# A change to a kernel

A Trainium2 kernel in raw Bass. Each change is traced through the code before it is run; then its result is given, and at the end why.

## The inputs

From the reference program:

~~~python
D_MODEL = 1024
BATCH = 1
SEQ = 512
DEPTH = 2
N_MIXERS = 2
N_LAYERS_A = (DEPTH + 1) // 2
N_LAYERS_B = DEPTH // 2
FOX_HEADS = 16
FOX_HEAD_DIM = D_MODEL // FOX_HEADS
Q_BLOCK = 128
FOX_IN = 4 * D_MODEL + FOX_HEADS
RET_HEADS = 4
RET_QK_DIM = D_MODEL // RET_HEADS
RET_V_DIM = 2 * D_MODEL // RET_HEADS
RET_CHUNK = 128
RET_IN = 2 * RET_HEADS * RET_QK_DIM + 2 * RET_HEADS * RET_V_DIM
N_GROUPS = 4
EXPERTS_PER_GROUP = 8
N_EXPERTS = N_GROUPS * EXPERTS_PER_GROUP
TOP_K = 2
EXPERT_FF = D_MODEL // 2
MOE_BLOCK = 128
EPS = 1e-6
NEG_INF = -1e30
ROPE_BASE = 10000.0
F32 = jnp.float32
GRID_W = 64
CTX_LEN = 256
ROPE_THETA = 10000.0
NORM_EPS = 1e-6
HEAD_DIM = 64
A_HEADS = 8
A_KV_HEADS = 2
A_WINDOW = 128
A_BLOCK = 128
B_HEADS = 8
B_Q_LORA = 384
B_KV_LORA = 256
B_NOPE = 64
B_ROPE = 32
B_V = 64
B_BLOCK = 128
C_HEADS = 16
C_KH = 8
C_KW = 16
A_WIDTH = A_HEADS * HEAD_DIM
A_KV_WIDTH = A_KV_HEADS * HEAD_DIM
B_WIDTH = B_HEADS * B_V
AB_MIX = A_WIDTH + B_WIDTH
def setup_inputs(seed=0):
    out = dict(first_inputs(seed))
    for name, value in second_inputs(seed + 1).items():
        if name != "x":
            out[name + "_2"] = value
    return out
def setup_inputs(seed=0):
    import zlib
    import numpy as np
    out = dict(_drawn_inputs(seed))
    spreads = {}
    factors = {'ret_gn_gain': 5.112,
     'norm_mix': 3.351,
     'router_group_b': 4.847,
     'router_expert_b': 5.041,
     'norm_final': 2.852,
     'ctx_2': 2.843,
     'ada_b_2': 7.329,
     'norm_g_2': 8.0,
     'a_sink_2': 8.0,
     'b_q_norm_g_2': 8.0,
     'b_w_uq_2': 4.763,
     'b_kv_norm_g_2': 8.0,
     'c_rpb_2': 7.887}
    for name, (base, spread) in spreads.items():
        noise = np.random.default_rng([zlib.crc32(name.encode()), seed]).standard_normal(out[name].shape)
        drawn = base * np.exp(spread * noise) if base else spread * noise
        out[name] = __import__('jax').numpy.asarray(drawn.astype(out[name].dtype))
    for name, factor in factors.items():
        out[name] = (out[name] * factor).astype(out[name].dtype)
    return out
~~~

## The kernel

This version passes the check below. Parts that the changes do not touch are left out, as marked.

~~~python
from contextlib import ExitStack
import numpy as np
import concourse.bass as bass
from concourse import mybir
F32 = mybir.dt.float32
U32 = mybir.dt.uint32
ALU = mybir.AluOpType
ACT = mybir.ActivationFunctionType
AXX = mybir.AxisListType.X
P = 128
D = 1024
KC = D // P
SEQ, CTX = 512, 256
NT, NCT = SEQ // P, CTX // P
NTA = NT + NCT
BANK = 512
EPS = 1e-6
NEG = -1e30
FOX_H, DH = 16, 64
# ... lines 20 to 28 left out
B_QK = B_NOPE + B_ROPE
# ... lines 30 to 32 left out
C_ID, C_CAUSAL, C_ANTI, C_ONES, C_BEFORE = 0, 128, 256, 384, 512
# ... lines 34 to 57 left out
        for at, fn in ((at_cos, np.cos), (at_sin, np.sin)):
# ... lines 59 to 69 left out
    at = GRID - 1 - n // 2
    wide[:, :, at:at + n] = rpb
    return np.stack([wide[:, :, GRID - 1 - q:2 * GRID - 1 - q] for q in range(GRID)], 1)
def build(nc, io):
    ctx = ExitStack()
    with ctx:
# ... lines 76 to 84 left out
        H = sb("H", [P, NT, D])
        HC = sb("HC", [P, NCT, D])
        XT = sb("XT", [P, KC, NTA * P])
# ... lines 88 to 90 left out
        modc = sb("modc", [P, 2, 24, 2])
        amod = sb("amod", [P, 2, KC, 2])
# ... lines 93 to 98 left out
        s2 = rt[:, 10, 0:64].rearrange("p (a b) -> p a b", a=4)
# ... lines 100 to 102 left out
        gates = sb("gates", [P, 2, NT])
# ... lines 104 to 111 left out
        ident = cst[:, C_ID:C_ID + P]
        ones = cst[:, C_ONES:C_ONES + P]
        def bank(i, n=BANK, p=P):
            return psum[0:p, i * BANK:i * BANK + n]
        def region(at, *shape):
            n = int(np.prod(shape))
            assert at + n <= arena_f, (at, shape)
            v = arena[:, at:at + n]
            names = "abcd"[:len(shape)]
            if len(shape) == 1:
                return v
            return v.rearrange(f"p ({' '.join(names)}) -> p {' '.join(names)}",
                               **{m: s for m, s in zip(names, shape)})
        class Count:
# ... lines 126 to 131 left out
            def then(self, eng, ins):
                self.on(ins)
                eng.wait_ge(self.sem, self.n)
        dve_step = Count("dve_step")
        act_step = Count("act_step")
        pool_step = Count("pool_step")
# ... lines 138 to 163 left out
        class Stage:
# ... lines 165 to 170 left out
            def inline(self):
                timeline.remove(self)
                return self
            def s(self, name):
                return sem(f"{self.kind or self.tag}_{name}")
            def at(self, name):
                return sum(x.totals().get(name, 0) for x in self.earlier)
            def pe(self, pe): pass
            def act(self, act): pass
            def dve(self, dve): pass
            def pool(self, pool): pass
            def sp(self, sp): pass
        class Start(Stage):
            ROWS = region(0, P)
            BIAS = region(128, P)
            ZERO = rt[:, 0:8, :].rearrange("p a b -> p (a b)")
            def act(self, act):
                act.dma_start(cst[:, :], io["consts"]).then_inc(self.s("const"), 16)
                act.dma_start(H[:, :, :], io["x"][0].rearrange("(t p) d -> p t d", p=P)).then_inc(self.s("rows"), 16)
                def vec(at, ap):
                    n = ap.shape[0]
                    act.dma_start(self.ROWS[at:at + n, :], ap).then_inc(self.s("vec"), 16)
# ... lines 193 to 204 left out
                act.dma_start(sinkb[:, :], io["a_sink_2"][0].partition_broadcast(P)).then_inc(self.s("vec"), 16)
# ... lines 206 to 209 left out
            def dve(self, dve):
                dve.memset(region(0, 2 * P), 0.0).then_inc(self.s("clear"), 1)
                dve.memset(cmod[:, :, :], 0.0)
                dve.memset(self.ZERO[:, :], 0.0).then_inc(self.s("zero"), 1)
                dve.memset(top8[:, 0, :, :], NEG)
                dve.wait_ge(self.s("turned"), 1)
                dve.tensor_copy(adab[:, :], bank(1, 48))
                dve.tensor_copy(cols[:, 0:V_FP], bank(0, V_FP)).then_inc(self.s("cols"), 1)
                dve.wait_ge(self.s("vec"), 11 * 16)
                dve.tensor_scalar(rt[:, 11, 0:8], sinkb[:, :], -1.0, None, ALU.mult)
            def pe(self, pe):
                pe.wait_ge(self.s("const"), 16)
                pe.wait_ge(self.s("vec"), 11 * 16)
                pe.wait_ge(self.s("clear"), 1)
                pe.transpose(bank(0, P), self.ROWS[:, :], ident)
                pe.transpose(bank(1, P), self.BIAS[:, :], ident).then_inc(self.s("turned"), 1)
# ... lines 226 to 241 left out
        def squares(stage, act, rows, junk):
# ... lines 243 to 246 left out
            i.then_inc(stage.s("squares"), 1)
            roots(stage, act, len(rows))
        def roots(stage, act, n):
            act.wait_ge(stage.s("inv"), stage.at("inv") + 1)
            act.activation(st[:, 2, 0:n], st[:, 1, 0:n], ACT.Sqrt).then_inc(stage.s("root"), 1)
        def inverse_roots(stage, dve, n, width):
            ms, inv, y0, y = st[:, 0, 0:n], st[:, 1, 0:n], st[:, 2, 0:n], st[:, 3, 0:n]
            dve.wait_ge(stage.s("squares"), stage.at("squares") + 1)
            dve_step.then(dve, dve.tensor_scalar(ms, ms, 1.0 / width, EPS, ALU.mult, ALU.add))
            dve.reciprocal(inv, ms).then_inc(stage.s("inv"), 1)
            dve.wait_ge(stage.s("root"), stage.at("root") + 1)
# ... lines 258 to 260 left out
            dve.tensor_tensor(y, y, y0, ALU.mult).then_inc(stage.s("rstd"), 1)
            dve.wait_ge(stage.s("rstd"), stage.at("rstd") + 1)
        def root_of(dve, ms, y, t, out):
            dve_step.then(dve, dve.tensor_scalar(y.bitcast(U32), ms.bitcast(U32), -0.5, float(0x5F3759DF), ALU.mult, ALU.add))
            for k in range(3):
                dve_step.then(dve, dve.tensor_tensor(t, ms, y, ALU.mult))
                dve_step.then(dve, dve.scalar_tensor_tensor(t, t, -0.5, y, ALU.mult, ALU.mult))
                dve_step.then(dve, dve.scalar_tensor_tensor(out if k == 2 else y, t, 1.5, y, ALU.add, ALU.mult))
        class Norm(Stage):
            kind = "norm"
            def totals(self):
                return dict(squares=1, inv=1, root=1, rstd=1, rows_a=len(range(0, self.tiles, self.side)),
                            rows_v=self.tiles - len(range(0, self.tiles, self.side)),
# ... lines 274 to 281 left out
            def act(self, act):
                squares(self, act, [self.rows[:, t, :] for t in range(self.tiles)], self.junk)
                act.wait_ge(self.s("rstd"), self.at("rstd") + 1)
                for t in range(0, self.tiles, self.side):
                    act.activation(self.scaled[:, t, :], self.rows[:, t, :], ACT.Copy, scale=st[:, 3, t:t + 1])\
                        .then_inc(self.s("rows_a"), 1)
                for c in range(0, self.chunks, self.side):
                    act.wait_ge(self.s("turned"), self.at("turned") + c + 1)
                    act.activation(self.out(c), bank(c % 8, self.tiles * P), ACT.Identity,
                                   scale=self.gain(c), bias=self.shift(c) if self.shift else 0.0)\
                        .then_inc(self.s("out_a"), 1)
            def out(self, c):
                return self.dst[:, c, self.tok0:self.tok0 + self.tiles * P]
            def dve(self, dve):
                n = self.tiles
                inverse_roots(self, dve, n, self.width)
                for t in (x for x in range(n) if x % self.side):
                    dve.tensor_scalar(self.scaled[:, t, :], self.rows[:, t, :], st[:, 3, t:t + 1], None, ALU.mult)\
                        .then_inc(self.s("rows_v"), 1)
# ... lines 301 to 306 left out
            def pe(self, pe):
                pe.wait_ge(self.s("rows_a"), self.at("rows_a") + self.totals()["rows_a"])
                if self.side > 1:
                    pe.wait_ge(self.s("rows_v"), self.at("rows_v") + self.totals()["rows_v"])
                for c in range(self.chunks):
                    for t in range(self.tiles):
                        i = pe.transpose(bank(c % 8)[:, t * P:(t + 1) * P], self.scaled[:, t, c * P:(c + 1) * P], ident)
                    i.then_inc(self.s("turned"), 1)
# ... lines 315 to 337 left out
            def pe(self, pe, first=0, last=None):
                for j in self.jobs[first:last]:
                    for a in j["after"]:
                        self.taken(pe, a)
                    for u in j["units"]:
                        Weights.wait(pe, u)
                    i = j["fill"](pe, [bank(b) for b in j["banks"]])
                    i.then_inc(self.s("filled"), 1)
# ... lines 346 to 352 left out
            def dve(self, dve):
                self.drains(dve, "v")
            def act(self, act):
                self.drains(act, "a")
# ... lines 357 to 379 left out
        def copy_out(side, dst, scale=None):
# ... lines 381 to 407 left out
        class OutProj(Stage):
# ... lines 409 to 420 left out
            def gates(self):
# ... lines 422 to 449 left out
            def dve(self, dve):
# ... lines 451 to 456 left out
                for n, (t, half) in enumerate(self.jobs()):
# ... lines 458 to 464 left out
                    if n >= 2:
                        dve.wait_ge(self.s("summed"), self.at("summed") + n - 1)
                    g = self.gate[:, int(t >= NT), half * BANK:(half + 1) * BANK]
                    dve.tensor_tensor(self.tmp[:, n % 2, :], bank(self.bank0 + n % 4), g, ALU.mult).then_inc(self.s("added"), 1)
            def pool(self, pool):
                if self.layer is None:
                    return
                for n, (t, half) in enumerate(self.jobs()):
                    dst = self.row(t)[:, half * BANK:(half + 1) * BANK]
                    pool.wait_ge(self.s("added"), self.at("added") + n + 1)
                    pool.tensor_tensor(dst, self.tmp[:, n % 2, :], dst, ALU.add).then_inc(self.s("summed"), 1)
            def act(self, act):
                for g in self.gates():
                    act.wait_ge(self.s("spread"), self.at("spread") + g + 1)
                    act.activation(self.gate[:, g, :], psum[:, 6 * BANK:8 * BANK], ACT.Copy).then_inc(self.s("gate"), 1)
        class Attend(Stage):
# ... lines 481 to 561 left out
            def act(self, act):
                for n in self.steps():
# ... lines 564 to 573 left out
                    if n < self.units:
# ... lines 575 to 582 left out
                        act.activation(self.P[:, n % 4, 0:hi - lo], self.s_at(n, lo, hi), ACT.Exp,
                                       bias=sm[:, 0, n:n + 1], accum_out=sm[:, 1, n:n + 1]).then_inc(self.s("exp"), 1)
            def before_exp(self, act, n):
                pass
            def maximum(self, dve, n):
                k, h, i = self.unit[n]
                adds = self.add(i) if self.add and not self.masks_on_pe and k == 0 else []
                for c0, c1, a in adds:
                    ins = dve.tensor_tensor(self.s_at(n, c0, c1), self.s_at(n, c0, c1), a, ALU.add)
# ... lines 592 to 594 left out
                if self.sink:
                    dve_step.then(dve, ins)
                    ins = dve.tensor_tensor(sm[:, 0, n:n + 1], sm[:, 0, n:n + 1], self.nsink[:, h:h + 1], ALU.min)
# ... lines 598 to 622 left out
        class RowNorm(Stage):
# ... lines 624 to 631 left out
            def act(self, act):
                act.dma_start(self.g, self.gain.partition_broadcast(P)).then_inc(self.s("gain"), 16)
                squares(self, act, [H[:, t, :] for t in range(NT)], region(8192, D))
                if self.out_ is not None:
                    for t in range(NT):
                        act.wait_ge(self.s("made"), self.at("made") + t + 1)
                        act.dma_start(self.out_[0, t * P:(t + 1) * P, :], self.y[:, t, :]).then_inc(self.s("stored"), 16)
                    act.wait_ge(self.s("stored"), self.at("stored") + 16 * NT)
            def dve(self, dve):
                inverse_roots(self, dve, NT, D)
                dve.wait_ge(self.s("gain"), self.at("gain") + 16)
                for t in range(NT):
                    dst = H[:, t, :] if self.out_ is None else self.y[:, t, :]
                    dve.scalar_tensor_tensor(dst, H[:, t, :], st[:, 3, t:t + 1], self.g, ALU.mult, ALU.mult)\
                        .then_inc(self.s("made"), 1)
        def slot_view(i):
            return rt[:, i, :].rearrange("p (t e) -> p t e", t=NT)
        class Route(Stage):
# ... lines 650 to 655 left out
            def load(self, pool):
# ... lines 657 to 660 left out
                pool.dma_start(rbias[:, 0:N_GROUPS], io["router_group_b"][self.l].partition_broadcast(P)).then_inc(self.s("loaded"), 16)
                pool.dma_start(rbias[:, N_GROUPS:NR], io["router_expert_b"][self.l].partition_broadcast(P)).then_inc(self.s("loaded"), 16)
            def act(self, act):
                act.wait_ge(self.s("tops"), self.at("tops") + 1)
                for t in range(NT):
                    act.activation(top8[:, 3, t, :], top8[:, 0, t, :], ACT.Exp, bias=rt[:, 9, 8 + t:9 + t],
                                   accum_out=rt[:, 9, 16 + t:17 + t])
                act.activation(rt[:, 9, 20:24], rt[:, 9, 12:16], ACT.Exp).then_inc(self.s("exps"), 1)
# ... lines 669 to 683 left out
            def dve(self, dve):
                def step(i):
                    dve_step.then(dve, i)
                G, EL, MSK, DEST, TMP, OV = top8[:, 0], slot_view(0), slot_view(1), slot_view(5), slot_view(6), slot_view(7)
# ... lines 688 to 767 left out
            def pool(self, pool):
                if self.l == 0:
                    blocks_cleared(pool)
                pool.wait_ge(self.s("dest"), self.at("dest") + 1)
                for t in range(NT):
                    for k in range(2):
                        pool.indirect_dma_start(xg_dram, bass.IndirectOffsetOnAxis(ap=didx[:, k, t:t + 1], axis=0),
                                                self.rows[:, t, :], None).then_inc(self.s("scattered"), 16)
                pool.wait_ge(self.s("scattered"), self.at("scattered") + 16 * 2 * NT)
        class Experts(Stage):
# ... lines 778 to 797 left out
            def s(self, name):
                return sem(f"{self.tag if name[:2] == 'x_' else self.kind}_{name}")
# ... lines 800 to 935 left out
            def act(self, act):
                def rows(m):
                    act.dma_start(self.XG[m % 2], self.xgp[m]).then_inc(self.s(f"rows{m % 2}"), 16)
                def result(e):
# ... lines 940 to 942 left out
                    act.activation(self.Y, bank(5), ACT.Copy).then_inc(self.s("y"), 1)
# ... lines 944 to 958 left out
                with act.If(n > 0):
                    for j in range(EXTRA):
                        with act.If(n > j):
# ... lines 962 to 965 left out
                            act.activation(self.Y, bank(5), ACT.Copy).then_inc(self.s("x_y"), 1)
# ... lines 967 to 969 left out
            def pool(self, pool):
                pool.memset(self.HR[BR:P], 0.0).then_inc(self.s("padded"), 1)
                pool.nop().then_inc(self.s("open"), 1)
        class Combine(Stage):
            kind = "combine"
            YG = region(0, 2, NT, D)
            def totals(self):
                return {f"got{t}": 32 for t in range(NT)}
            beside = None
            def pe(self, pe):
                if self.beside:
                    self.beside.pe(pe)
            def act(self, act):
                if self.beside:
                    self.beside.act(act)
            def sp(self, sp):
                for t in range(NT):
                    sp.wait_ge(self.s(f"got{t}"), self.at(f"got{t}") + 32)
            def pool(self, pool):
                for t in range(NT):
                    for k in range(2):
                        pool.indirect_dma_start(self.YG[:, k, t, :], None, y_dram,
                                                bass.IndirectOffsetOnAxis(ap=didx[:, k, t:t + 1], axis=0))\
                            .then_inc(self.s(f"got{t}"), 16)
            def dve(self, dve):
                if self.beside:
                    self.beside.dve(dve)
                for t in range(NT):
                    dve.wait_ge(self.s(f"got{t}"), self.at(f"got{t}") + 32)
# ... lines 999 to 1004 stand in the diff
                self.half, self.z, self.c, self.nc_, self.tmp, self.QT, self.KT = half, z, c, nc_, tmp, QT, KT
                self.us = ()
            def ds(self, name):
                return sem(f"decay{self.half}_{name}")
            def sp(self, sp):
                for u in self.us:
                    Weights.load(sp, u)
                if not self.half:
                    clear_blocks(sp)
            def pool(self, pool):
                pool.memset(self.QT[64:66, :, :], 1.0).then_inc(self.ds("ones"), 1)
                pool.memset(self.KT[64:66, :, :], 1.0).then_inc(self.ds("ones"), 1)
            def dve(self, dve):
                if not self.half:
# ... lines 1019 to 1023 left out
                    dve_step.then(dve, dve.scalar_tensor_tensor(tmp, z, 0.0, tmp, ALU.min, ALU.subtract))
                    dve_step.then(dve, dve.memset(z, 1.0))
                    dve_step.then(dve, dve.tensor_tensor_scan(c, z, tmp, 0.0, ALU.mult, ALU.add))
                    dve.tensor_scalar(self.nc_[0:FOX_H], c, -1.0, None, ALU.mult).then_inc(self.ds("cum"), 1)
                self.drains(dve, "v", 0 if self.half else 1)
            def act(self, act):
                if not self.half:
                    tmp = self.tmp[0:FOX_H]
                    act.wait_ge(self.ds("abs"), 1)
                    act.activation(tmp, tmp, ACT.Exp, scale=-1.0).then_inc(self.ds("log"), 1)
                    act.wait_ge(self.ds("log"), 1)
                    act.activation(tmp, tmp, ACT.Ln, bias=1.0).then_inc(self.ds("log"), 1)
                    act.wait_ge(self.ds("cum"), 1)
                act.wait_ge(self.ds("ones"), 2)
                for h in range(8):
                    g = 8 * self.half + h
                    act.dma_start(self.QT[64:65, h, :], self.c[g:g + 1, :]).then_inc(self.ds("laid"), 16)
# ... lines 1041 to 1043 left out
        def use_units(stage, *us):
            def sp(eng):
                for u in us:
                    Weights.load(eng, u)
            stage.sp = sp
        def loads(stage, *pairs):
            def pool(eng):
                for dst, src in pairs:
                    eng.dma_start(dst, src).then_inc(stage.s("small"), 16)
# ... lines 1053 to 1063 stand in the diff
            QT, KT = region(12288, 8, SEQ), region(16384, 8, SEQ)
            V, GT = region(20480, NT, 512), region(22528, 4, SEQ)
            c, nc_, z, tmp = (region(24576 + 512 * i, SEQ) for i in range(4))
            bf = rt[:, 11, 16:17]
            norm = Norm("n0", H, D, NT, gain_cols(V_MIX), None, XT, 0, region(0, NT, D))
            w = io["fox_w_in"][0]
            def small(pool):
                pool.dma_start(wr[:, :, 0:FOX_H], w[:, 4 * D:4 * D + FOX_H].rearrange("(c p) g -> p c g", p=P)).then_inc(sem("forget_w"), 16)
# ... lines 1072 to 1074 left out
            for g in range(2):
                p = FoxProducts(f"fox{g}", g, z, c, nc_, tmp, QT, KT)
                us = [Weights.add((0, KC, 512, w[:, D * i + 512 * g:D * i + 512 * (g + 1)])) for i in range(4)]
                p.us = us
                if g == 0:
                    def fill(pe, ps):
                        for k in range(KC):
                            i = pe.matmul(ps[0][0:FOX_H, :], wr[:, k, 0:FOX_H], XT[:, k, 0:SEQ], start=(k == 0), stop=(k == KC - 1))
                        return i
                    p.job("v", fill, lambda eng, ps: eng.tensor_scalar(z[0:FOX_H], ps[0][0:FOX_H, :], bf[0:FOX_H], None, ALU.add))
                for i, (dst, scale) in enumerate(((QT, DH ** -0.5), (KT, 1.0))):
                    for n in range(4):
                        def take(eng, ps, dst=dst, n=n, scale=scale):
                            if n % 2:
                                eng.activation(dst[0:64, 2 * n, :], ps[0][0:64, :], ACT.Copy, scale=scale)
                                return eng.activation(dst[0:64, 2 * n + 1, :], ps[0][64:128, :], ACT.Copy, scale=scale)
                            eng.tensor_scalar(dst[0:64, 2 * n, :], ps[0][0:64, :], scale, None, ALU.mult)
                            return eng.tensor_scalar(dst[0:64, 2 * n + 1, :], ps[0][64:128, :], scale, None, ALU.mult)
                        p.job("va"[n % 2], mm_T(us[i], 0, KC, 512, (n * P, n * P + P), XT, 0, SEQ), take,
                              units=(us[i],), release=(1,) if n == 3 else ())
                for t in range(NT):
                    s = "va"[t % 2]
                    p.job(s, mm_R(us[2], 0, KC, 512, 0, 512, XT, t), copy_out(s, V[:, t, :]), units=(us[2],),
                          release=(1,) if t == 3 else ())
                for n in range(4):
                    p.job("a", mm_T(us[3], 0, KC, 512, (n * P, n * P + P), XT, 0, SEQ), act_out(GT[:, n, :], ACT.Sigmoid),
                          units=(us[3],), release=(1,) if n == 3 else ())
                causal = cst[:, C_CAUSAL:C_CAUSAL + P]
                Attend(f"fa{g}", 8, NT, lambda i: (0, (i + 1) * P),
                       lambda h, i: [(0, (i + 1) * P, QT[0:66, h, i * P:(i + 1) * P], KT[0:66, h, 0:(i + 1) * P])],
                       lambda i: range(i + 1),
                       lambda h, kt: V[:, kt, h * DH:(h + 1) * DH], lambda q: GT[:, q, :],
# ... lines 1107 to 1109 left out
        def place(tag):
            return next(k for k, stage in enumerate(timeline) if stage.tag == tag)
        def free_in_fox(i):
            return place(("n0", "fa1", "fa1", "fa1", "fo1")[i])
        def free_in_retention(i):
            return place("rn3")
        def moe(layer, after):
            rows = region(0, NT, D)
# ... lines 1118 to 1127 stand in the diff
        R_TMP = region(15360, 2, 4, SEQ)
        R_BN, R_MV = region(24000, NT, 6), region(24064, NT, 2)
        class Retain(Stage):
            kind = "retain"
            def totals(self):
                return dict(scored=NT, decayed=NT, weighed=NT, squares=1, inv=1, root=1, rstd=1, normed=NT, gated=NT, turned=4, laid=2)
            def __init__(self, tag, h, inner, first):
                super().__init__(tag)
# ... lines 1136 to 1138 left out
            def pe(self, pe):
# ... lines 1140 to 1152 left out
                for c in range(4):
                    for i in range(NT):
                        m = pe.transpose(bank(4 + c)[:, i * P:(i + 1) * P], R_Y[:, i, c * P:(c + 1) * P], ident)
                    m.then_inc(self.s("turned"), 1)
                self.inner.pe(pe, self.first)
            def dve(self, dve):
# ... lines 1159 to 1167 left out
                dve.tensor_copy(st[:, 0, 0:NT], R_MV[:, :, 1]).then_inc(self.s("squares"), 1)
# ... lines 1169 to 1185 left out
            def pool(self, pool):
                for i in range(NT):
                    pool.wait_ge(self.s("normed"), self.at("normed") + i + 1)
                    pool.tensor_tensor(R_Y[:, i, :], R_Y[:, i, :], R_G[:, i, :], ALU.mult).then_inc(self.s("gated"), 1)
            def act(self, act):
                roots(self, act, NT)
                for c in range(1, 4, 2):
                    i = self.take(act, c)
                i.then_inc(self.s("laid"), 1)
# ... lines 1195 to 1215 left out
        def retention():
# ... lines 1217 to 1219 left out
            def modulation_unit(n):
                layer, q = columns[n]
# ... lines 1222 to 1244 left out
            for h in range(RET_H):
# ... lines 1246 to 1259 left out
                for t in range(NT):
                    p.job("a", mm_R(uv, 0, KC, 512, 0, 512, XT, t), act_out(R_V[:, t, :], ACT.Copy), units=(uv,),
# ... lines 1262 to 1265 left out
                for t in range(NT):
                    p.job("a", mm_R(ug, 0, KC, 512, 0, 512, XT, t), act_out(R_G[:, t, :], ACT.Silu), units=(ug,),
# ... lines 1268 to 1271 left out
                inner = Products(f"rq{h}", width=4).inline()
# ... lines 1273 to 1277 left out
                else:
                    ms = [modulation_unit(3 * h + i) for i in range(3)]
                    use_units(inner, *ms)
                    turned = None
                    for i, m in enumerate(ms):
                        then = modulation(inner, m, *columns[3 * h + i])
                        if turned:
                            turned()
                        turned = then
                    turned()
                    first = len(inner.jobs)
                r = Retain(f"rn{h}", h, inner, first)
                u = Weights.add((0, 4, D, io["ret_w_out"][0][512 * h:512 * (h + 1), :]))
# ... lines 1291 to 1351 stand in the diff
                     lambda c, g=g: modc[:, layer, c, g:g + 1], XT, tok0, region(0, NT, D))
        def tok_T(p, us, at, k, n, cs, x, dst, take_of, eng, ctx_too=True, release=False):
            p.job(eng, mm_T(us, at, k, n, cs, x, 0, SEQ), take_of(dst[:, 0:SEQ]), units=(us,),
                  release=(1,) if release and not ctx_too else ())
            if ctx_too:
                p.job(eng, mm_T(us, at, k, n, cs, x, SEQ, CTX), take_of(dst[:, SEQ:SEQ + CTX]), units=(us,),
                      release=(1,) if release else ())
        def mixer_a():
            QT, KT = region(12288, 8, NTA * P), region(18432, NTA * P)
            V, ZT = region(19968, NTA, P), region(20736, 4, NTA * P)
            QR, KR, TMP = region(0, 2, 512), region(1024, 2, P), region(1536, 4, 256)
            w = io["ab_in_w_2"][0]
            p = Products("pa")
            uq = Weights.add((0, KC, 512, w[:, 0:512]))
# ... lines 1366 to 1372 stand in the diff
                while len(pend) > n:
                    f = pend.pop(0)
                    turned[f[0] % 2] = f[1]()
            for t in range(NTA):
                cos = cst[:, C_COSA + 32 * t:C_COSA + 32 * (t + 1)]
                sin = cst[:, C_SINA + 32 * t:C_SINA + 32 * (t + 1)]
                buf = QR[:, t % 2, :]
                if t < NT:
                    take = rope_rows(buf.rearrange("p (h i two) -> p h i two", h=8, two=2),
                                     lambda ps: ps[0][:, 0:512].rearrange("p (h i two) -> p h i two", h=8, two=2),
# ... lines 1383 to 1385 left out
                made = p.job("v", mm_R(uq, 0, KC, 512, 0, 512, XT, t), take, units=(uq,), release=(1,) if t == NTA - 1 else (),
                             after=[turned[t % 2]] if turned[t % 2] else [], scratch=True)
                def later(t=t, buf=buf, made=made):
                    def take(eng, ps):
                        for g in range(2):
                            for hh in range(2):
                                src = ps[0][hh * DH:(hh + 1) * DH, g * 2 * P:(g + 1) * 2 * P].rearrange("p (c t) -> p c t", c=2)
                                i = eng.activation(QT[g * DH:(g + 1) * DH, 4 * g + hh:4 * g + 4:2, t * P:(t + 1) * P],
                                                   src, ACT.Copy, scale=DH ** -0.5)
# ... lines 1395 to 1400 left out
            for t in range(NTA):
# ... lines 1402 to 1404 left out
                def take(dve, ps, t=t, kr=kr, cos=cos, sin=sin):
# ... lines 1406 to 1408 left out
                    return rope_rows(kr.rearrange("p (h i two) -> p h i two", h=2, two=2),
# ... lines 1410 to 1444 left out
        class LoraNorms(Stage):
# ... lines 1446 to 1459 left out
            def act(self, act):
                for i, (k, t) in enumerate(self.items):
                    rows, dst, at, width = self.sides[k]
                    act.wait_ge(self.p.s("taken_v"), self.p.at("taken_v") + (t // 2 + 1 if k == 0 else 3 + t + 1))
                    if k == 0 and t % 2:
                        act.wait_ge(self.p.s("taken_a"), self.p.at("taken_a") + t // 2 + 1)
                    ins = act.activation(self.JUNK[:, 0:width], rows[:, t, :], ACT.Square, accum_out=s2[:, 0, i:i + 1])
                    act_step.then(act, ins)
                    if t == NTA - 1:
                        ins = act.nop()
                        ins.then_inc(self.s("squares"), 1)
            def out_act(self, act):
                for i in range(0, 10, 2):
                    act.wait_ge(self.s("turned"), i + 1)
                    src, dst, gain = self.target(i)
                    act.activation(dst, src, ACT.Copy, scale=gain)
            JUNK = region(8704, 512)
            def dve(self, dve):
                for k in range(2):
                    rows, dst, at, width = self.sides[k]
                    w = slice(NTA * k, NTA * (k + 1))
                    ms, y0, y, r = (s2[:, j, w] for j in range(4))
                    dve.wait_ge(self.s("squares"), k + 1)
# ... lines 1483 to 1487 left out
            def out_dve(self, dve):
                for i in range(1, 10, 2):
                    dve.wait_ge(self.s("turned"), min(i - i % 4 + 4, 10))
                    src, dst, gain = self.target(i)
                    dve.tensor_scalar(dst, src, gain, None, ALU.mult)
            def pe(self, pe):
                pe.wait_ge(self.p.s("taken_a"), self.p.at("taken_a") + self.p.count["a"])
                for i, (k, c, ctx_) in enumerate(self.places()):
                    pe.wait_ge(self.s("scaled"), NTA * (k + 1))
                    src, dst, gain = self.target(i)
                    rows = self.sides[k][0]
                    for n, t in enumerate(range(NT, NTA) if ctx_ else range(NT)):
                        ins = pe.transpose(src[:, n * P:(n + 1) * P], rows[:, t, c * P:(c + 1) * P], ident)
                    ins.then_inc(self.s("turned"), 1)
        class LoraProducts(Products):
            norms = None
            def pe(self, pe):
                super().pe(pe)
                self.norms.pe(pe)
            def act(self, act):
                self.drains(act, "a", 0, 2 * NTA)
                self.norms.act(act)
                self.drains(act, "a", 2 * NTA)
                self.norms.out_act(act)
            def dve(self, dve):
                self.drains(dve, "v", 0, 2 * NTA)
                self.norms.dve(dve)
                self.norms.out_dve(dve)
        def mixer_b():
            cqT, ckvT, KR = region(12288, 3, NTA * P), region(14592, 2, NTA * P), region(16128, NTA, B_ROPE)
            QT, KT = region(16320, 4, NTA * P), region(19392, 4, NTA * P)
            V, ZT = region(22464, NTA, 256), region(24000, 2, NTA * P)
            CQ, CKV = region(4608, NTA, Q_LORA), region(6912, NTA, KV_LORA)
            TMP = region(8448, 4, 64)
# ... lines 1522 to 1554 left out
            scale = B_QK ** -0.5
# ... lines 1556 to 1610 left out
        class Neighbours(Attend):
            table = 1
            TT = region(22528, 2, 2, 14, GRID)
            def load(self, act, h):
                for j0, p0 in ((1, 0), (0, GRID)):
                    act.dma_start(self.TT[p0:p0 + GRID, h // 2 % 2, h % 2], io["bands"][self.h0 + h, :, j0:j0 + 14, :])\
                        .then_inc(self.s(f"bias{h // 2 % 2}"), 16)
# ... lines 1618 to 1633 left out
            def pool(self, pool):
                self.band(pool, range(4, self.heads))
# ... lines 1636 to 1643 left out
            def act(self, act):
                for h in range(4):
                    self.neighbours.load(act, h)
                super().act(act)
            def pool(self, pool):
                self.neighbours.band(pool, range(4))
        def mixer_c():
            w = io["c_in_w_2"][0]
            for g in range(2):
                QT, KT = region(6144, 2, 4, SEQ), region(10240, 8, NTA // 2 * P)
# ... lines 1654 to 1659 left out
                for n in range(4):
                    def take(dve, ps, n=n, QT=QT):
                        for hh in range(2):
                            for half in (slice(0, DH), slice(DH, P)):
                                i = dve.tensor_scalar(QT[half, hh, n, :], ps[0][hh * DH:(hh + 1) * DH, :], DH ** -0.5, None, ALU.mult)
                        return i
                    p.job("v", mm_T(us[0], 0, KC, 512, (n * P, n * P + P), XT, 0, SEQ), take, units=(us[0],),
                          release=(1,) if n == 3 else ())
                for n in range(4):
                    def latent_keys(act, ps, n=n, KT=KT):
                        for hh in range(2):
                            r = slice(hh * DH, (hh + 1) * DH)
                            act.activation(KT[0:DH, 2 * n + hh, :], ps[0][r, 0:3 * P], ACT.Copy)
                            i = act.activation(KT[DH:P, 2 * n + hh, 0:P], ps[0][r, 3 * P:SEQ], ACT.Copy)
                        return i
                    def context_keys(act, ps, n=n, KT=KT):
                        for hh in range(2):
                            i = act.activation(KT[DH:P, 2 * n + hh, P:3 * P], ps[0][hh * DH:(hh + 1) * DH, 0:CTX], ACT.Copy)
                        return i
                    p.job("a", mm_T(us[1], 0, KC, 512, (n * P, n * P + P), XT, 0, SEQ), latent_keys, units=(us[1],))
                    p.job("a", mm_T(us[1], 0, KC, 512, (n * P, n * P + P), XT, SEQ, CTX), context_keys, units=(us[1],),
                          release=(1,) if n == 3 else ())
                for t in range(NTA):
                    s = "va"[t % 2]
                    p.job(s, mm_R(us[2], 0, KC, 512, 0, 512, XT, t), copy_out(s, V[:, t, :]), units=(us[2],),
                          release=(1,) if t == NTA - 1 else ())
                for n in range(4):
                    tok_T(p, us[3], 0, KC, 512, (n * P, n * P + P), XT, ZT[:, n, :], lambda d: act_out(d, ACT.Silu), "a", False, n == 3)
                def scores(h, i, QT=QT, KT=KT):
                    q = QT[:, h % 2, h // 2, i * P:(i + 1) * P]
                    return [(P, 4 * P, q[0:DH], KT[0:DH, h, :]), (4 * P, 7 * P, q[DH:P], KT[DH:P, h, :])]
                a = Neighbours(f"na{g}", 8, NT, lambda i: (P, P + 768), scores,
                               lambda i: range(NTA), lambda h, kt, V=V: V[:, kt, h * DH:(h + 1) * DH],
                               lambda r, ZT=ZT: ZT[:, r, :])
                a.h0 = 8 * g
                p.neighbours = a
# ... lines 1696 to 1702 stand in the diff
        block = ctx.enter_context(nc.Block())
        n_stage = len(timeline)
        def run(eng, what):
            for k, stage in enumerate(timeline):
                for other in done:
                    since = k - stage.slack.get((what, other), 0)
                    if since > 0:
                        eng.wait_ge(done[other], since)
                dict(pe=stage.pe, act=stage.act, dve=stage.dve, pool=stage.pool)[what](eng)
                eng.drain().then_inc(done[what], 1)
        @block.sync
        def _(sp):
            for stage in timeline:
                stage.sp(sp)
# ... lines 1717 to 1737 left out
    io = {k[3:]: nc.dram_tensor(k, a.shape, mybir.dt.from_np(a.dtype), kind="ExternalInput").ap() for k, a in arrays.items()}
# ... lines 1739 to 1742 left out
~~~

## The check

Each version is built for the chip and then run in the instruction-level simulator with its race detector on. The run must end, and the outputs must be finite and agree with the reference within bounds. A version can fail by a data race, a semaphore race, a deadlock, NaN or inf, wrong values, a read of memory that it has not written, or a refusal by the build. The simulator fills memory that was never written with NaN and refuses most reads of bytes that still belong to an earlier tile.

## Change 1, to the kernel above

~~~diff
--- before.py
+++ after.py
@@ -999,6 +999,74 @@
                     for k in range(2):
                         dve_step.then(dve, dve.scalar_tensor_tensor(H[:, t, :], self.YG[:, k, t, :], gates[:, k, t:t + 1],
                                                                     H[:, t, :], ALU.mult, ALU.add))
+        class CombineNorms(Combine):
+            Z, ROWS = region(2 * NT * D, NT, D), region(NT * D, NT, D)
+            G, JUNK = region(21504, D), region(22528, D)
+            ZEROS = [region(12288, 8, NTA * P)[(1 - g) * DH:(2 - g) * DH, 4 * g:4 * g + 4, :] for g in range(2)]
+            one, two = slice(0, NT), slice(NT, 2 * NT)
+            def act(self, act):
+                act.dma_start(self.G, io["norm_final"].partition_broadcast(P)).then_inc(self.s("gain"), 16)
+                self.beside.act(act)
+                for t in range(NT):
+                    act.wait_ge(self.s("summed"), t + 1)
+                    act_step.then(act, act.activation(self.JUNK, H[:, t, :], ACT.Square, accum_out=s2[:, 0, t:t + 1]))
+                    act.wait_ge(self.s("weighted"), t + 1)
+                    i = act.activation(self.JUNK, self.Z[:, t, :], ACT.Square, accum_out=s2[:, 0, NT + t:NT + t + 1])
+                    if t + 1 < NT:
+                        act_step.then(act, i)
+                i.then_inc(self.s("squares"), 1)
+                act.wait_ge(self.s("rstd"), 1)
+                for t in range(0, NT, 2):
+                    act.activation(self.ROWS[:, t, :], self.Z[:, t, :], ACT.Copy, scale=s2[:, 3, t:t + 1]).then_inc(self.s("rows_a"), 1)
+                for c in range(0, KC, 2):
+                    act.wait_ge(self.s("turned"), c + 1)
+                    act.activation(XT[:, c, 0:SEQ], bank(c), ACT.Identity, scale=amod[:, 0, c, 0:1], bias=modc[:, 0, c, 0:1])
+            def dve(self, dve):
+                self.beside.dve(dve)
+                dve.wait_ge(self.s("gain"), 16)
+                for t in range(NT):
+                    dve.wait_ge(self.s(f"got{t}"), self.at(f"got{t}") + 32)
+                    for k in range(2):
+                        i = dve.scalar_tensor_tensor(H[:, t, :], self.YG[:, k, t, :], gates[:, k, t:t + 1], H[:, t, :], ALU.mult, ALU.add)
+                        if k == 0:
+                            dve_step.then(dve, i)
+                    i.then_inc(self.s("summed"), 1)
+                    dve.wait_ge(self.s("summed"), t + 1)
+                    dve.tensor_tensor(self.Z[:, t, :], H[:, t, :], self.G, ALU.mult).then_inc(self.s("weighted"), 1)
+                dve.wait_ge(self.s("weighted"), NT)
+                dve.wait_ge(self.s("squares"), 1)
+                dve_step.then(dve, dve.tensor_scalar(s2[:, 0, self.one], s2[:, 0, self.one], 1.0 / D, EPS, ALU.mult, ALU.add))
+                root_of(dve, *(s2[:, j, self.one] for j in (0, 2, 3, 1)))
+                r, ms = s2[:, 1, self.one], s2[:, 0, self.two]
+                dve_step.then(dve, dve.tensor_tensor(s2[:, 2, self.one], r, r, ALU.mult))
+                dve_step.then(dve, dve.tensor_tensor(ms, ms, s2[:, 2, self.one], ALU.mult))
+                dve_step.then(dve, dve.tensor_scalar(ms, ms, 1.0 / D, EPS, ALU.mult, ALU.add))
+                root_of(dve, *(s2[:, j, self.two] for j in (0, 2, 3, 1)))
+                dve.tensor_tensor(s2[:, 3, self.one], r, s2[:, 1, self.two], ALU.mult).then_inc(self.s("rstd"), 1)
+                dve.wait_ge(self.s("rstd"), 1)
+                for t in range(1, NT, 2):
+                    dve.tensor_scalar(self.ROWS[:, t, :], self.Z[:, t, :], s2[:, 3, t:t + 1], None, ALU.mult).then_inc(self.s("rows_v"), 1)
+                for c in range(1, KC, 2):
+                    dve.wait_ge(self.s("turned"), c + 1)
+                    dve.tensor_scalar(XT[:, c, 0:SEQ], bank(c), amod[:, 0, c, 0:1], modc[:, 0, c, 0:1], ALU.mult, ALU.add)
+            def pool(self, pool):
+                super().pool(pool)
+                for x in self.ZEROS:
+                    pool_step.then(pool, pool.memset(x, 0.0))
+                pool.wait_ge(self.s("rstd"), 1)
+                for t in range(NT):
+                    pool.tensor_scalar(H[:, t, :], self.Z[:, t, :], s2[:, 1, t:t + 1], None, ALU.mult)
+            def pe(self, pe):
+                self.beside.pe(pe)
+                pe.wait_ge(self.beside.s("out_a"), self.beside.at("out_a") + KC)
+                for t0 in range(0, NT, 2):
+                    pe.wait_ge(self.s("rows_a"), t0 // 2 + 1)
+                    pe.wait_ge(self.s("rows_v"), t0 // 2 + 1)
+                    for c in range(KC):
+                        for t in range(t0, t0 + 2):
+                            i = pe.transpose(bank(c)[:, t * P:(t + 1) * P], self.ROWS[:, t, c * P:(c + 1) * P], ident)
+                        if t0 + 2 == NT:
+                            i.then_inc(self.s("turned"), 1)
         class FoxProducts(Products):
             def __init__(self, tag, half, z, c, nc_, tmp, QT, KT):
                 super().__init__(tag)
@@ -1053,11 +1121,6 @@
                 eng.wait_ge(stage.s("small"), stage.at("small") + 16 * len(pairs))
             stage.pool = pool
             stage.small = 16 * len(pairs)
-        def zeros(stage, *parts):
-            def pool(eng):
-                for x in parts:
-                    eng.memset(x, 0.0)
-            stage.pool = pool
         def gain_cols(at):
             return lambda c: cols[:, at + c:at + c + 1]
         def fox():
@@ -1118,10 +1181,10 @@
             norm = Norm(f"nf{layer}", H, D, NT, gain_cols(V_FFN + KC * layer), None, XT, 0, rows)
             norm.pool = Route(f"rt{layer}", layer, rows).load
             Experts(f"ex{layer}", layer, after)
-            combine = Combine(f"cb{layer}")
+            combine = (CombineNorms if layer else Combine)(f"cb{layer}")
             if layer:
                 combine.beside = Norm("m01", HC, D, NCT, lambda c: amod[:, 0, c, 1:2], lambda c: modc[:, 0, c, 1:2], XT, SEQ,
-                                      region(2 * NT * D, NCT, D), side=1, junk=region(2 * NT * D + NCT * D, D)).inline()
+                                      region(18432, NCT, D), side=1, junk=region(18432 + NCT * D, D)).inline()
         R_ROT, R_DEC = region(20480, 2, SEQ), region(21504, RET_H, SEQ)
         R_Q, R_K, R_V, R_G = region(3072, 2, SEQ), region(4096, 2, SEQ), region(5120, NT, RET_DV), region(7168, NT, RET_DV)
         R_ST, R_Y, R_YT = region(9216, NT, SEQ), region(11264, NT, RET_DV), region(0, 4, SEQ)
@@ -1291,61 +1354,6 @@
                 o = OutProj(f"ro{h}", u, 4, R_YT, NT, bank0=4, ready=r.laid())
                 o.slack = {("pe", "dve"): 1}
                 use_units(o, u)
-        class TwoNorms(Stage):
-            Z, ROWS, JUNK = region(0, NT, D), region(NT * D, NT, D), region(2 * NT * D, 2, D)
-            G = region(2 * NT * D + 2 * D, D)
-            one, two = slice(0, NT), slice(NT, 2 * NT)
-            def act(self, act):
-                act.dma_start(self.G, io["norm_final"].partition_broadcast(P)).then_inc(self.s("gain"), 16)
-                for t in range(NT):
-                    i = act.activation(self.JUNK[:, 0, :], H[:, t, :], ACT.Square, accum_out=s2[:, 0, t:t + 1])
-                    act_step.then(act, i)
-                for t in range(0, NT, 2):
-                    act.wait_ge(self.s("weighted"), t + 1)
-                    i = act.activation(self.JUNK[:, 0, :], self.Z[:, t, :], ACT.Square, accum_out=s2[:, 0, NT + t:NT + t + 1])
-                    if t + 2 < NT:
-                        act_step.then(act, i)
-                i.then_inc(self.s("squares"), 1)
-                act.wait_ge(self.s("rstd"), 1)
-                for t in range(0, NT, 2):
-                    act.activation(self.ROWS[:, t, :], self.Z[:, t, :], ACT.Copy, scale=s2[:, 3, t:t + 1]).then_inc(self.s("rows_a"), 1)
-                for c in range(0, KC, 2):
-                    act.wait_ge(self.s("turned"), c + 1)
-                    act.activation(XT[:, c, 0:SEQ], bank(c), ACT.Identity, scale=amod[:, 0, c, 0:1], bias=modc[:, 0, c, 0:1])
-            def dve(self, dve):
-                dve.wait_ge(self.s("gain"), 16)
-                for t in range(NT):
-                    dve.tensor_tensor(self.Z[:, t, :], H[:, t, :], self.G, ALU.mult).then_inc(self.s("weighted"), 1)
-                for t in range(1, NT, 2):
-                    dve.wait_ge(self.s("weighted"), t + 1)
-                    i = dve.tensor_tensor_reduce(self.JUNK[:, 1, :], self.Z[:, t, :], self.Z[:, t, :], 1.0, 0.0, ALU.mult, ALU.add, s2[:, 0, NT + t:NT + t + 1])
-                    dve_step.then(dve, i)
-                dve.wait_ge(self.s("squares"), 1)
-                dve_step.then(dve, dve.tensor_scalar(s2[:, 0, self.one], s2[:, 0, self.one], 1.0 / D, EPS, ALU.mult, ALU.add))
-                root_of(dve, *(s2[:, j, self.one] for j in (0, 2, 3, 1)))
-                r, ms = s2[:, 1, self.one], s2[:, 0, self.two]
-                dve_step.then(dve, dve.tensor_tensor(s2[:, 2, self.one], r, r, ALU.mult))
-                dve_step.then(dve, dve.tensor_tensor(ms, ms, s2[:, 2, self.one], ALU.mult))
-                dve_step.then(dve, dve.tensor_scalar(ms, ms, 1.0 / D, EPS, ALU.mult, ALU.add))
-                root_of(dve, *(s2[:, j, self.two] for j in (0, 2, 3, 1)))
-                dve.tensor_tensor(s2[:, 3, self.one], r, s2[:, 1, self.two], ALU.mult).then_inc(self.s("rstd"), 1)
-                dve.wait_ge(self.s("rstd"), 1)
-                for t in range(1, NT, 2):
-                    dve.tensor_scalar(self.ROWS[:, t, :], self.Z[:, t, :], s2[:, 3, t:t + 1], None, ALU.mult).then_inc(self.s("rows_v"), 1)
-                for c in range(1, KC, 2):
-                    dve.wait_ge(self.s("turned"), c + 1)
-                    dve.tensor_scalar(XT[:, c, 0:SEQ], bank(c), amod[:, 0, c, 0:1], modc[:, 0, c, 0:1], ALU.mult, ALU.add)
-            def pool(self, pool):
-                pool.wait_ge(self.s("rstd"), 1)
-                for t in range(NT):
-                    pool.tensor_scalar(H[:, t, :], self.Z[:, t, :], s2[:, 1, t:t + 1], None, ALU.mult)
-            def pe(self, pe):
-                pe.wait_ge(self.s("rows_a"), NT // 2)
-                pe.wait_ge(self.s("rows_v"), NT // 2)
-                for c in range(KC):
-                    for t in range(NT):
-                        i = pe.transpose(bank(c)[:, t * P:(t + 1) * P], self.ROWS[:, t, c * P:(c + 1) * P], ident)
-                    i.then_inc(self.s("turned"), 1)
         def mod_norms(layer):
             for g, (rows, tiles, tok0) in enumerate(((H, NT, 0), (HC, NCT, SEQ))):
                 Norm(f"m{layer}{g}", rows, D, tiles, lambda c, g=g: amod[:, layer, c, g:g + 1],
@@ -1366,7 +1374,7 @@
             uk = Weights.add((0, KC, 256, w[:, 512:768]))
             uz = Weights.add((0, KC, 512, w[:, 768:1280]))
             use_units(p, uq, uk, uz)
-            zeros(p, *(QT[(1 - g) * DH:(2 - g) * DH, 4 * g:4 * g + 4, :] for g in range(2)))
+            p.slack = {(e, "pool"): 1 for e in ("pe", "act", "dve")}
             turned = [None, None]
             pend = []
             def flush(n):
@@ -1696,7 +1704,7 @@
                 u = Weights.add((0, 4, D, io["c_out_w_2"][0][512 * g:512 * (g + 1), :]))
                 use_units(OutProj(f"oc{g}", u, 4, ZT, NT, 1), u)
         parts = [lambda: Start("start"), fox, lambda: moe(0, free_in_fox), retention, lambda: moe(1, free_in_retention),
-                 lambda: TwoNorms("nfin"), mixer_a, mixer_b,
+                 mixer_a, mixer_b,
                  lambda: mod_norms(1), mixer_c, lambda: RowNorm("last", io["final_g_2"], io["out"])]
         for part in parts:
             part()
~~~

### Trace

1. The diff, hunk by hunk.
 - `CombineNorms(Combine)` is added. It uses arena regions Z, ROWS, G, JUNK and ZEROS, tiles `s2`, H and XT, banks 0..7, and semaphores `combine_gain/summed/weighted/squares/rstd/rows_a/rows_v/turned`.
 - `zeros` is removed.
 - `moe(1)` builds `CombineNorms`; its inline norm `m01` moves its rows to 18432 and its junk to 20480.
 - `TwoNorms` is removed.
 - In `mixer_a`, the zeroing is replaced by `p.slack` of 1 on pool for pe, act and dve.
 - `nfin` leaves the list of parts.

2. Arena ranges, in fp32 columns. YG is 0..8192, ROWS 4096..8192, Z 8192..12288, and ZEROS lie inside 12288..18432. The m01 rows are 18432..20480 and its junk 20480..21504. G is 21504..22528 and JUNK 22528..23552. The only overlap is ROWS with `YG[:, 1]`. Fox already uses columns to 26624, so the bound holds.

3. Can ROWS be written while YG is still read or filled? Both writers wait for `rstd`. DVE issues that increment after its loop over all t, which waited `got0..got3` at +32 and `summed` up to 4. The second read of YG carries `summed`; the first is stepped. Every gather and read is therefore complete, and the overlap is safe.

4. Does the class body build? The comprehension in `ZEROS` uses `region`, `NTA`, `P` and `DH`, which come from the enclosing function or the module, not from the class. `root_of`, `Norm` and `s2` are defined before use. `zeros` has one printed caller, and it is removed; left-out lines cannot be checked.

5. Start of the stage. `run` makes each engine wait for every engine's done count, and no slack is printed for cb1. ACT starts the G load, then runs m01. DVE runs `inverse_roots` for m01: ACT squares, DVE inv, ACT root, DVE rstd. With `side=1` all rows and outputs belong to ACT. PE waits for `rows_a` and transposes. None of these needs `summed`, so there is no cycle between m01 and the new part.

6. DVE loop. At t=0 it waits for gain 16 and got0. The k=0 operation is stepped; the k=1 operation increments `summed` to 1 and DVE waits for 1; then Z[0] increments `weighted` to 1. At t=2 the values are 3 and 3, at t=3 they are 4 and 4. The Vector page warns that a same-engine read after write needs a semaphore. H from k=0 to k=1 has `dve_step`, H to Z has `summed`, and Z to its later reads has `weighted >= NT`.

7. ACT loop. At t=0, `summed >= 1`, H square into JUNK, stepped; `weighted >= 1`, Z square into JUNK, stepped. At t=3 the H square is stepped and the Z square increments `squares` to 1. JUNK is rewritten only after a step. The accumulators are `s2[:,0,0:4]` and `s2[:,0,4:8]`, each column written once. DVE reads them after `squares`, and all earlier ACT writes were waited for before that last issue. This covers the deleted `tensor_tensor_reduce` as well.

8. Do DVE's H update for t=1 and ACT's H read for t=0 collide? The tiles differ. H[t] is not written again until Pool, after `rstd`. `rstd` follows `squares`, so ACT is finished; DVE's Z reads of H precede `weighted` 4. H is ordered.

9. Root chain. The first `root_of` uses columns 0:4 with out in row 1; r² goes to row 2; ms of columns 4:8 is multiplied and offset; the second root goes to `s2[:,1,4:8]`; `s2[:,3,0:4]` is the product. Each link is stepped inside `root_of` or at the call. The formula equals the removed one, and Pool still scales Z by row 1, so the values agree.

10. PSUM. m01 outputs read banks 0..7. PE waits `out_a` at + KC, which is 8 ACT increments under side=1, before its first new transpose. Pass t0=0 needs rows_a 1 and rows_v 1 (tiles 0 and 1) and fills columns 0..255 of all eight banks. Pass t0=2 needs 2 and 2 and fills columns 256..511.

11. Could the second pass damage the first half, or meet a reader? The PSUM page says `first_mm` clears bits, not data, and that four transposes packed into one bank, all with `first_mm`, are fine because nothing accumulates. `turned` rises only in pass two, after bank c is complete. ACT reads bank 0 at turned 1 and DVE bank 1 at turned 2, while PE has moved to higher banks. No bank is shared.

12. Semaphores. The printed `Combine` uses only `got*`, so all other `combine_*` names start at zero and serve one stage; the absolute thresholds are right. `got` for cb1 starts from `at` = 32. The m01 counters are named `norm_*` and stay separate from `combine_rows_a` and `combine_turned`.

13. Pool. Four pairs of gathers are issued, ZEROS are set with `pool_step`, then `rstd`, then four H writes. The gathers write YG, disjoint from ZEROS. Pool reads Z and `s2`, both SBUF, so the operands are legal. Each H write uses the same partitions as its input.

14. The slack: pa may begin on pe, act and dve while Pool still clears QT or writes H. The printed pa buffers are QR, KR and TMP at 0..2560, QT from 12288, then KT, V and ZT from 18432 to 23808. Z at 8192..12288 is untouched. QT data for g goes to partitions g*64.. and heads 4g..4g+3; ZEROS cover the opposite 64 partitions of those heads. pa reads XT, which Pool does not write, and no printed pa line touches `s2` or H.

15. Who waits for the zeros before attention reads QT? The stage after pa waits done[pool] through pa by default. Even a slack of 1 there would still cover cb1's Pool pass. The zeros precede cb1's drain on Pool, so the read is covered either way. The attention's own slack is left out.

16. G and JUNK (21504..23552) lie under ZT. Their users are DVE and ACT, and pa still waits for done of both. The gathers into 0..8192 were seen complete by DVE before its done. QR writes are therefore safe.

17. `XT[:, :, 0:SEQ]` is written by ACT (even c) and DVE (odd c), and m01 writes columns 512..767. pa's PE waits for both engines. sp skips no wait of its own, since `TwoNorms` had no sp method. The bodies of Experts and Weights, including any transfer still open in 12288..23552, are left out and cannot be judged.

18. Weighing. No fault appears in the printed lines. The riskiest new access is Pool's work running into pa: H and ZEROS writes under the slack. It is closed by the opposite-partition slices and by the next stage's done[pool] wait. The ROWS-over-YG overlap is closed by `rstd`. What remains is hidden slack or arena use. The forecast is a pass.

Verdict before the run: it passes the check (chance of passing: 84 in 100).

### Result

The version passed the check. It also gave the right result on a Trainium2 chip.

## Why change 1 passed

A near version failed with a data race:

~~~text
RaceCondition: Serialization hazard (Pool instruction with Q7 core 0 writing SBUF partitions 64-79 then Pool instruction with Q7 core 4 writing SBUF partitions 64-79): the earlier instruction is Pool instruction #72 and engine Pool is only synchronized with Pool instructions through #63 when the current instruction issues; two Q7 cores both reading, or both writing, the same 16 SBUF partitions at the same time can corrupt data and hang the Pool engine (seen on trn2 hardware). Make the Pool engine wait for the earlier instruction's completion before it issues the current one.
Earlier instruction:
[cut]
~~~

From that version to this one:

~~~diff
--- before.py
+++ after.py
@@ -1053,5 +1053,5 @@
                 super().pool(pool)
                 for x in self.ZEROS:
-                    pool.memset(x, 0.0)
+                    pool_step.then(pool, pool.memset(x, 0.0))
                 pool.wait_ge(self.s("rstd"), 1)
                 for t in range(NT):
~~~

`ZEROS` for `g=0` is `[64:128, 0:4, :]`, for `g=1` `[0:64, 4:8, :]`. The cores count from an operand's start partition, so the first memset puts core 0 on partitions 64-79. The H writes, `pool.tensor_scalar(H[:, t, :], ...)`, start at 0 and put core 4 there. The addresses differ, but two cores may not write the same 16 partitions at once. The second memset reaches only 0-63, with cores 0 to 3 as in the H writes.

Here `pool_step.then(pool, pool.memset(x, 0.0))` makes Pool wait for each memset before it goes on. In the near version the plain memset had no such wait. The message shows core 0 then core 4 writing 64-79, with Pool synchronized only through #63 when #72 was still open. The pair is likely the `g=0` memset and the first H write; the cut text does not name them. `pool.wait_ge(self.s("rstd"), 1)` does not help: the DVE chain behind it never waits for the memsets. The rule comes from the message and is real on trn2. The Trainium skill adds that consecutive Pool instructions are no barrier between cores.

The overlap of ROWS with `YG[:, 1]` is ordered by `rstd`, which follows the last `summed`.

The trace in hindsight. The forecast was right, but the trace missed the risk that the near version exposes. Step 13 noted "ZEROS are set with `pool_step`, then `rstd`, then four H writes" and closed Pool on legal operands; it never compared start partition 64 with start partition 0. Step 18 therefore ranked Pool running into pa as riskiest and named other closing lines. Steps 3, 10 and 14 hold on recount: `rstd` comes after the last YG read, PE waits for 8 `out_a` increments, and pa's printed buffers miss Z at 8192..12288. Steps 4, 15 and 17 left doubts on unprinted lines (other `zeros` callers, attention's slack, open transfers); the pass shows that none of them breaks this version.

To carry over. When a change puts a Pool instruction that starts at partition 64 before one that starts at 0 and covers 64-79, and both write (or both read) those partitions, check that Pool waits for the first one's completion, even if the addresses are disjoint. A wait on another engine's semaphore serves only if that engine's chain includes the first instruction.
